# A change to a kernel

A Trainium2 kernel in Tile. Each change is traced through the code before it is run; then its result is given, and at the end why.

## The inputs

From the reference program:

~~~python
D_MODEL = 1024
BATCH = 1
SEQ = 512
DEPTH = 1
N_META = 16
NORM_EPS = 1e-6
ATT_HEADS = 8
ATT_QK_DIM = 64
ATT_V_DIM = 2 * ATT_QK_DIM
ATT_QK_WIDTH = ATT_HEADS * 2 * ATT_QK_DIM
ATT_WIDTH = ATT_HEADS * ATT_V_DIM
Q_BLOCK = 128
DN_HEADS = 8
DN_K_DIM = 128
DN_V_DIM = 128
DN_KEY_WIDTH = DN_HEADS * DN_K_DIM
DN_WIDTH = DN_HEADS * DN_V_DIM
DN_CONV = 4
DN_CONV_CH = 2 * DN_KEY_WIDTH + DN_WIDTH
DN_CHUNK = 64
IN_SIZES = (ATT_QK_WIDTH, ATT_QK_WIDTH, ATT_WIDTH, ATT_WIDTH,
            DN_KEY_WIDTH, DN_KEY_WIDTH, DN_WIDTH, DN_WIDTH, DN_HEADS, DN_HEADS,
            D_MODEL, D_MODEL)
IN_DIM = sum(IN_SIZES)
kernel_name = 'hybrid_diffattn_gdn_block'
_drawn_inputs = setup_inputs
def setup_inputs(seed: int = 0) -> dict:
    key = jax.random.key(seed)
    ks = jax.random.split(key, 20)
    nrm = jax.random.normal
    dt = jnp.exp(jax.random.uniform(ks[8], (DEPTH, DN_HEADS)) * (math.log(0.1) - math.log(0.001))
                 + math.log(0.001))
    return {
        'x': nrm(ks[0], (BATCH, SEQ, D_MODEL), jnp.float32),
        'meta_tokens': nrm(ks[1], (N_META, D_MODEL), jnp.float32),
        'norm_w': 1.0 + 0.02 * nrm(ks[2], (DEPTH, D_MODEL), jnp.float32),
        'w_in': nrm(ks[3], (DEPTH, D_MODEL, IN_DIM), jnp.float32) * D_MODEL ** -0.5,
        'lambda_q1': 0.1 * nrm(ks[4], (DEPTH, ATT_QK_DIM), jnp.float32),
        'lambda_k1': 0.1 * nrm(ks[5], (DEPTH, ATT_QK_DIM), jnp.float32),
        'lambda_q2': 0.1 * nrm(ks[6], (DEPTH, ATT_QK_DIM), jnp.float32),
        'lambda_k2': 0.1 * nrm(ks[7], (DEPTH, ATT_QK_DIM), jnp.float32),
        'attn_norm_w': 1.0 + 0.02 * nrm(ks[9], (DEPTH, ATT_V_DIM), jnp.float32),
        'conv_w': nrm(ks[10], (DEPTH, DN_CONV, DN_CONV_CH), jnp.float32) * DN_CONV ** -0.5,
        'a_log': jnp.log(jax.random.uniform(ks[11], (DEPTH, DN_HEADS), jnp.float32, 1.0, 16.0)),
        'dt_bias': dt + jnp.log(-jnp.expm1(-dt)),
        'dn_norm_w': 1.0 + 0.02 * nrm(ks[12], (DEPTH, DN_V_DIM), jnp.float32),
        'w_branch_attn': nrm(ks[13], (DEPTH, ATT_WIDTH, D_MODEL), jnp.float32) * ATT_WIDTH ** -0.5,
        'w_branch_delta': nrm(ks[14], (DEPTH, DN_WIDTH, D_MODEL), jnp.float32) * DN_WIDTH ** -0.5,
        'w_out': nrm(ks[15], (DEPTH, D_MODEL, D_MODEL), jnp.float32) * D_MODEL ** -0.5,
        'final_norm_w': 1.0 + 0.02 * nrm(ks[16], (D_MODEL,), jnp.float32),
    }
def setup_inputs(seed=0):
    import zlib
    import numpy as np
    out = dict(_drawn_inputs(seed))
    spreads = {}
    factors = {'norm_w': 3.842,
     'lambda_k1': 7.321,
     'lambda_q2': 7.785,
     'lambda_k2': 2.936,
     'attn_norm_w': 8.0,
     'dn_norm_w': 8.0,
     'final_norm_w': 2.856}
    for name, (base, spread) in spreads.items():
        noise = np.random.default_rng([zlib.crc32(name.encode()), seed]).standard_normal(out[name].shape)
        drawn = base * np.exp(spread * noise) if base else spread * noise
        out[name] = __import__('jax').numpy.asarray(drawn.astype(out[name].dtype))
    for name, factor in factors.items():
        out[name] = (out[name] * factor).astype(out[name].dtype)
    return out
~~~

## The kernel

This version passes the check below. Parts that the changes do not touch are left out, as marked.

~~~python
from contextlib import ExitStack
import numpy as np
import concourse.bass as bass
import concourse.tile as tile
from concourse import mybir
from concourse.masks import make_identity
from concourse._compat import with_exitstack
F32 = mybir.dt.float32
F32R = mybir.dt.float32r
BF16 = mybir.dt.bfloat16
AF = mybir.ActivationFunctionType
ALU = mybir.AluOpType
AX = mybir.AxisListType
PSUM = bass.MemoryType.PSUM
P = 128
D = 1024
KB = D // P
NM = 16
SEQ = 512
L = NM + SEQ
H = 8
NC = SEQ // P
EPS = 1e-6
LAM_INIT = 0.2
NEG = -1e30
COL = dict(aq=0, ak=1024, av=2048, az=3072, dq=4096, dk=5120, dv=6144, dz=7168, db=8192, ga=8208, gd=9232)
AHEAD = 4
# ... lines 28 to 40 left out
ORDER = dense_order()
PASSES = ((0, 0), (0, 1), (1, 0))
BANKS = dict(pd=2, pat=2, pdl=2)
ALL_BANKS = 6
PE, DVE, ACT, POOL, SP = "PE", "DVE", "ACT", "POOL", "SP"
SLOTS = dict(raw=3, w=2, wo=4, psc=1, xp=2, y=2, kT=2, qT=2, ktd=2, vr=2, E=2, eg=1, AT=2, MT=2, sc=2, km=1,
             ts=1, msub=1, TT=1, aq=2, ak=1, vT=1, vs=1, e=4, pT=2, pm=2, ao=1, br=8, th=4)
COLD = 10500
class Task:
    def __init__(self, gen, rank, time, src):
        self.gen, self.rank, self.time, self.src, self.want, self.slot = gen, rank, time, src, (), 0
        self.issued = None
class Plan:
    HOP = {PE: 200, DVE: 130, ACT: 140, POOL: 90, SP: 0}
    def __init__(self, slots, kinds, banks):
        self.free = dict.fromkeys((PE, DVE, ACT, POOL, SP), 0.0)
        self.slots = {k: [(0.0, SP, i) for i in range(n)] for k, n in slots.items()}
        self.slots["bank"] = [(0.0, SP, i) for i in range(banks)]
        self.kinds = dict(kinds)
        self.events, self.tasks = {}, []
        self.task, self.engine, self.end, self.arrival = None, None, 0.0, 0.0
        self.dma = self.hwdge = 0.0
    def here(self):
        if self.arrival:
            return self.arrival, SP
        return (self.end, self.engine) if self.engine else (self.task.time, self.task.src)
    def spawn(self, gen, rank=None):
        time, src = self.here() if self.task else (0.0, SP)
        self.tasks.append(Task(gen, self.task.rank if rank is None else rank, time, src))
    def done(self, event):
        self.events[event] = self.here()
    def give(self, slots, which=0):
        if slots in self.kinds:
            self.kinds[slots] += 1
            slots = "bank"
        self.slots[slots].append((*self.here(), which))
    def spend(self, engine, ns):
        if self.task is None:
            self.free[engine] += ns
        else:
            assert engine == self.engine, (engine, self.engine)
            self.end += ns
    def transfer(self, nbytes):
        begin = self.end if self.engine else 0.0
        self.hwdge = max(begin + 600, self.hwdge) + 460
        self.dma = max(self.dma, self.hwdge) + nbytes / 360 + 20
        self.arrival = self.dma + 900
    def resume(self, task, engine, begin):
        self.task, self.engine, self.end, self.arrival = task, engine, begin, 0.0
        task.want = next(task.gen, None)
        task.time, task.src = self.here()
        task.issued = self.end if self.arrival else None
        if engine:
            self.free[engine] = self.end
        if task.want is None:
            self.tasks.remove(task)
        self.task = self.engine = None
    def wait(self, task, since):
        if task.issued is not None and isinstance(task.want, tuple):
            task.time = task.issued
        task.time, task.src = max((task.time, task.src), since)
        self.resume(task, None, 0.0)
    def settle(self):
        moved = True
        while moved:
            moved = False
            for task in sorted(self.tasks, key=lambda t: t.rank):
                if task.want == ():
                    self.wait(task, (0.0, SP))
                elif isinstance(task.want, tuple):
# ... lines 111 to 116 left out
                    free.sort()
                    *since, task.slot = free.pop(0)
                    self.wait(task, tuple(since))
                elif task.want in self.events:
# ... lines 121 to 124 left out
    def run(self):
        self.settle()
        while self.tasks:
            best = None
            for task in self.tasks:
# ... lines 130 to 135 left out
                elif eng in (DVE, ACT):
                    t += 130
                key = max(t, self.free[eng]), task.rank
                if best is None or key < best[0]:
                    best = key, task
# ... lines 141 to 144 left out
    def __init__(self, n):
        self.n = n
    def event(self, j):
        return f"product {self.n}, {j}"
class Engine:
    def __init__(self, plan, name, real):
        self.plan, self.name, self.real = plan, name, real
    def __getattr__(self, op):
        real = getattr(self.real, op)
        def emit(*args, **kw):
            slow = 2 if self.name == PE and self.plan.end < COLD else 1
            self.plan.spend(self.name, self.time(op, args, kw) * slow)
            if op == "dma_start":
                o = kw["out"]
                self.plan.transfer(4 * int(np.prod(o.shape)))
            return real(*args, **kw)
        return emit
    def time(self, op, args, kw):
# ... lines 163 to 181 left out
        if self.name == ACT:
            return (51 if op == "copy" and psum else 94) + n / 1.2 + 50 * scalar + 93 * ("accum_out" in kw)
        if self.name == DVE:
            one = op in ("tensor_copy", "tensor_scalar", "tensor_scalar_mul", "tensor_scalar_add", "memset")
# ... lines 186 to 190 left out
def hybrid_block(ctx: ExitStack, tc: tile.TileContext, x, meta, wblk, wbd, wout, pcol, prow, out):
    nc = tc.nc
    plan = Plan(SLOTS, BANKS, ALL_BANKS)
    T, V, A, G, S = (Engine(plan, n, e) for n, e in
                     ((PE, nc.tensor), (DVE, nc.vector), (ACT, nc.scalar), (POOL, nc.gpsimd), (SP, nc.sync)))
    spawn, done = plan.spawn, plan.done
    ET = mybir.EngineType
    ctx.enter_context(tc.manual_schedule(engines={ET.PE, ET.DVE, ET.Activation, ET.Pool, ET.SP}))
    def pool(name, **kw):
        return ctx.enter_context(tc.tile_pool(name=name, bufs=1, **kw))
    uid = [0]
    def mk(pl, shape, dt, tag, bufs=None):
        uid[0] += 1
        kw = {} if bufs is None else {"bufs": bufs}
        return pl.tile(shape, dt, tag=tag, name=f"{tag}_{uid[0]}", **kw)
    cst, hnp, wp = pool("cst"), pool("hnp"), pool("wp")
    ps = pool("ps", space=PSUM)
    sctx, dctx, actx = ExitStack(), ExitStack(), ExitStack()
    sp = sctx.enter_context(tc.tile_pool(name="sp", bufs=1, side="right"))
    rp = pool("rp")
    dp = dctx.enter_context(tc.tile_pool(name="dp", bufs=1))
# ... lines 212 to 214 left out
    def bank(kind):
        return mk(ps, [P, 2, 512], F32, kind, SLOTS[kind]) if kind == "psc" else banks_[plan.task.slot]
    def give(kind, at=None):
        plan.give(kind, names_.index(at.tensor.name) if kind in BANKS else 0)
    def slot(pl, shape, dt, tag):
        return mk(pl, shape, dt, tag, SLOTS[tag])
    def const(shape, dt, name):
        return cst.tile(shape, dt, tag=name, name=name)
    ticks = {}
    def tick(event, n):
        ticks[event] = ticks.get(event, 0) + 1
        if ticks[event] == n:
            done(event)
    nwb = mk(sp, [P, D], F32, "nwb")
    mt = mk(sp, [P, 2 * P], F32, "mt")
    plan.free.update({ACT: 2000.0, DVE: 1000.0, POOL: 1200.0, SP: 630.0})
    ident = const([P, P], F32, "ident")
    make_identity(nc, ident)
    mhalf = const([P, 16], F32, "mhalf")
    V.memset(mhalf, -0.5)
    ones = const([P, P], F32, "ones")
    V.memset(ones, 1.0)
    same = mk(sp, [P, NM], F32, "same")
    samb = mk(sp, [P, KB, NM], F32, "samb")
    pc, pr = const([P, 106], F32, "pc"), mk(sp, [P, 272], F32, "pr")
    convw = pc[:, 0:96].rearrange("p (b j) -> p b j", j=4)
    identb, amask = const([P, P], BF16, "identb"), const([P, P], F32, "amask")
    upper, lower = (mk(sp, [P, P], F32, t) for t in ("upper", "lower"))
    blk16, upm = const([32, 32], F32, "blk16"), const([32, 32], F32, "upm")
    mmask = const([32, 4, 32], BF16, "mmask")
    rep16 = const([16, 32], F32, "rep16")
    phalf = const([P, 16], F32, "phalf")
    msub = mk(dp, [P, 32, 32], F32, "msub")
    wA, wD, nlam = (const([P, 1], F32, n) for n in ("wA", "wD", "nlam"))
    def constants():
        yield DVE
        V.tensor_reduce(out=same, in_=ident.rearrange("p (k t) -> p t k", t=NM), axis=AX.X, op=ALU.add)
        yield DVE
        V.tensor_copy(out=samb, in_=same.unsqueeze(1).broadcast_to([P, KB, NM]))
        done("same")
        yield POOL
        G.affine_select(out=upper, in_=ones, pattern=[[1, P]], base=0, channel_multiplier=-1,
                        compare_op=ALU.is_ge, fill=0.0)
        yield POOL
        G.affine_select(out=lower, in_=ones, pattern=[[-1, P]], base=0, channel_multiplier=1,
                        compare_op=ALU.is_ge, fill=0.0)
        b16 = blk16.rearrange("p (b t) -> p b t", t=16)
        yield POOL
        G.affine_select(out=b16, in_=ones[0:32, 0:32].rearrange("p (b t) -> p b t", t=16), pattern=[[-16, 2], [0, 16]],
                        base=0, channel_multiplier=1, compare_op=ALU.is_ge, fill=0.0)
        yield POOL
        G.affine_select(out=b16, in_=b16, pattern=[[16, 2], [0, 16]], base=15, channel_multiplier=-1,
                        compare_op=ALU.is_ge, fill=0.0)
        yield POOL
        G.memset(msub, 0.0)
        yield "x3"
        yield DVE
        V.tensor_copy(out=identb, in_=ident)
        yield DVE
        V.tensor_scalar(out=amask, in0=lower, scalar1=-1.0, scalar2=-NEG, op0=ALU.add, op1=ALU.mult)
        yield DVE
        V.tensor_tensor(out=upm, in0=blk16, in1=upper[0:32, 0:32], op=ALU.mult)
        for g in range(4):
            yield DVE
            V.tensor_scalar(out=mmask[:, g, :], in0=upm, scalar1=-1.0, scalar2=-NEG, op0=ALU.add, op1=ALU.mult)
        yield DVE
        V.tensor_copy(out=rep16[:, 0:16], in_=ident[0:16, 0:16])
        V.tensor_copy(out=rep16[:, 16:32], in_=ident[0:16, 0:16])
        V.memset(phalf, 0.5)
        yield "pc"
        yield DVE
        V.tensor_scalar_mul(out=wA, in0=pc[:, 104:105], scalar1=0.5 * (1.0 - LAM_INIT))
        V.tensor_scalar_mul(out=wD, in0=pc[:, 105:106], scalar1=0.5)
        lt = mk(sp, [P, 2, 64], F32, "lt")
        pl4 = pr[:, 0:256].rearrange("p (a b d) -> p a b d", a=2, b=2)
        yield DVE
        V.tensor_tensor(out=lt, in0=pl4[:, :, 0, :], in1=pl4[:, :, 1, :], op=ALU.mult)
        ls, le = mk(sp, [P, 2], F32, "ls"), mk(sp, [P, 2], F32, "le")
        yield DVE
        V.tensor_reduce(out=ls, in_=lt, axis=AX.X, op=ALU.add)
        yield ACT
        A.activation(out=le, in_=ls, func=AF.Exp)
        yield DVE
        V.tensor_tensor(out=nlam, in0=le[:, 1:2], in1=le[:, 0:1], op=ALU.subtract)
        yield DVE
        V.tensor_scalar_add(out=nlam, in0=nlam, scalar1=-LAM_INIT)
        done("const")
    weights = {}
    def split(n, raw):
        if n < len(ORDER) or n - len(ORDER) in (4, 5):
            kind, pl = "w", wp
        else:
            kind, pl = "wo", None
            yield "gp"
            pl = late["gp"]
        yield (kind,)
        yield ACT
        wh = mk(pl, [P, D], F32R, f"{kind}h", SLOTS[kind])
        A.copy(out=wh, in_=raw)
        wl = mk(pl, [P, D], F32R, f"{kind}l", SLOTS[kind])
        weights[n] = wh, wl
        done(f"wh{n}")
        yield DVE
        V.tensor_tensor(out=wl, in0=raw, in1=wh.bitcast(F32), op=ALU.subtract)
        give("raw")
        done(f"w{n}")
    def load_weights(n):
        yield ("raw",)
        yield SP
        raw = slot(wp, [P, D], F32, "raw")
        m = n - len(ORDER)
        S.dma_start(out=raw, in_=wblk[n] if m < 0 else wout[m // 4, :, m % 4 * D:m % 4 * D + D])
        spawn(split(n, raw), 0.3 if n < 2 else 0)
    xt = [mt[:, 0:P]] + [mk(sp, [P, D], F32, "xt", NC) for _ in range(NC)]
    wbr = mk(sp, [P, KB, 16], F32, "wbr")
    def loads():
        for n in range(1, NC + 1):
            yield SP
            S.dma_start(out=xt[n], in_=x[P * (n - 1):P * n, :])
            done(f"x{n}")
            if n == 1:
                yield SP
                S.dma_start(out=nwb, in_=prow[:, 1296:2320].broadcast_to([P, D]))
                done("nwb")
                yield SP
                S.dma_start(out=mt, in_=meta)
                done("x0")
            if n in (2, 3):
                yield from load_weights(n - 2)
        yield SP
        S.dma_start(out=pr, in_=prow[:, 0:272].broadcast_to([P, 272]))
        yield SP
        S.dma_start(out=pc, in_=pcol)
        done("pc")
        yield SP
        S.dma_start(out=wbr, in_=wbd)
        done("wbr")
        for n in range(2, len(ORDER) + 8):
            yield from load_weights(n)
    hn = [hnp.tile([P, KB, L], F32R, tag=t, name=t) for t in ("hnH", "hnL")]
    def normalise(n):
        yield f"x{n}"
        w = P if n == 0 else D
        ss, rs, dg = (mk(sp, [P, k], F32, t, 3) for k, t in ((1, "ss"), (1, "rs"), (P, "dg")))
        yield ACT
        A.activation(out=mk(sp, [P, D], F32, "sq", 1)[:, :w], in_=xt[n], func=AF.Square, accum_out=ss)
        def weigh():
            yield "nwb"
            yield DVE
            V.tensor_tensor(out=xt[n], in0=xt[n], in1=mt[:, P:2 * P] if n == 0 else nwb, op=ALU.mult)
            done(f"xw{n}")
        spawn(weigh())
        src = ss
        if n == 0:
            yield "same"
            yield ("pdl",)
            yield PE
            pt = bank("pdl")
            T.matmul(pt[:, 0:1], samb.rearrange("p k t -> p (k t)"), ss, start=True, stop=True)
            src = pt[:, 0:1]
        yield DVE
        V.tensor_scalar(out=ss, in0=src, scalar1=1.0 / D, scalar2=EPS, op0=ALU.mult, op1=ALU.add)
        if n == 0:
            give("pdl", pt)
        yield POOL
        G.tensor_tensor(out=rs, in0=ss, in1=mhalf[:, 0:1], op=ALU.pow)
        yield DVE
        V.tensor_scalar_mul(out=dg, in0=ident, scalar1=rs)
        yield f"xw{n}"
        def part(pt, dst):
            yield ACT
            A.copy(out=hn[0][dst], in_=pt)
            tick(f"hh{n}", 1 if n == 0 else 2)
            yield DVE
            V.tensor_tensor(out=hn[1][dst], in0=pt, in1=hn[0][dst].bitcast(F32), op=ALU.subtract)
            give("pat", pt)
            tick(f"hn{n}", 1 if n == 0 else 2)
        for hf in range(1 if n == 0 else 2):
            yield ("pat",)
            yield PE
            pt = bank("pat")
            if n == 0:
                T.matmul(pt[:, 0:P], xt[0], dg, start=True, stop=True)
                pt = pt[:, 0:P].rearrange("p (k t) -> p k t", t=NM)
                dst = (slice(None), slice(0, KB), slice(0, NM))
            else:
                pt = pt.rearrange("p (k t) -> p k t", t=P)
                for k in range(4):
                    T.matmul(pt[:, k, :], xt[n][:, (4 * hf + k) * P:(4 * hf + k + 1) * P], dg, start=True, stop=True)
                dst = (slice(None), slice(4 * hf, 4 * hf + 4), slice(NM + P * (n - 1), NM + P * n))
            spawn(part(pt, dst))
    FULL = [(0, 272), (272, 256)]
    BODY = [(NM, SEQ)]
    QSEG = [(12, 258), (270, 258)]
    SEGS = dict(dk=FULL, dv=FULL, dq=QSEG, ak=FULL, av=FULL)
# ... lines 410 to 415 left out
    def gates():
        yield "wbr"
        wbs = mk(sp, [P, KB, 2, 16], F32R, "wbs")
        yield ACT
        A.copy(out=wbs[:, :, 0, :], in_=wbr)
        yield DVE
        V.tensor_tensor(out=wbs[:, :, 1, :], in0=wbr, in1=wbs[:, :, 0, :].bitcast(F32), op=ALU.subtract)
        bdT = mk(sp, [32, L], F32, "bdT")
        for t0, nn in FULL:
            yield ("pat",)
# ... lines 426 to 438 left out
        pt = bank("pdl")
        bd = mk(sp, [P, 5, 16], F32, "bd")
        for n in range(5):
            t0 = NM + P * n if n < 4 else 0
            T.transpose(pt[:, 32 * n:32 * n + 32], bdT[:, t0:t0 + P], ident[0:32, 0:32])
        p4 = pt[:, 0:160].rearrange("p (n a c) -> p n a c", a=2, c=16)
        bl = mk(sp, [P, 5, 16], F32, "bl")
        yield DVE
        V.tensor_copy(out=bl, in_=p4[:, :, 1, :])
# ... lines 448 to 451 left out
        def gt(name, shape=(P, 5, 8)):
            return mk(sp, list(shape), F32, name)
        db = bd[:, :, 0:8]
        z, ab, e1, ge = gt("z"), gt("ab"), gt("e1"), gt("ge")
# ... lines 456 to 458 left out
        A.activation(out=ea, in_=pr[:, 256:264], func=AF.Exp)
# ... lines 460 to 477 left out
        yield DVE
        V.tensor_tensor(out=z, in0=bd[:, :, 8:16], in1=pr[:, 264:272].unsqueeze(1).broadcast_to([P, 5, 8]), op=ALU.add)
        yield DVE
        V.scalar_tensor_tensor(out=ab, in0=z, scalar=-1.0, in1=z, op0=ALU.mult, op1=ALU.max)
        yield ACT
        A.activation(out=u1, in_=ab, func=AF.Exp, scale=-1.0)
# ... lines 484 to 502 left out
        yield DVE
        V.scalar_tensor_tensor(out=g, in0=z, scalar=-1.0, in1=ea.unsqueeze(1).broadcast_to([P, 5, 8]), op0=ALU.mult,
                               op1=ALU.mult)
        yield "beta"
# ... lines 507 to 514 left out
        pt = bank("pdl")
        T.matmul(pt[:, 0:32], upper, gm4, start=True, stop=True)
        T.matmul(pt[:, 32:64], ones, gm4, start=True, stop=True)
        T.matmul(pt[0:32, 64:80], rep16, mv.rearrange("p k h -> p (k h)"), start=True, stop=True)
        yield DVE
        V.tensor_copy(out=flat(gc), in_=pt[:, 0:32])
        def decays():
            yield ACT
            A.activation(out=flat(egl), in_=pt[:, 32:64], func=AF.Exp)
            A.activation(out=egc, in_=gc, func=AF.Exp)
            yield DVE
            V.tensor_scalar_mul(out=negegc, in0=egc, scalar1=-1.0)
            V.tensor_tensor(out=flat(edl), in0=pt[:, 32:64], in1=flat(gc), op=ALU.subtract)
            yield ACT
            A.activation(out=edl, in_=edl, func=AF.Exp)
            tick("gates", 3)
            tick("pt", 2)
        spawn(decays())
        def rows():
            yield ("pdl",)
            yield PE
            p2 = bank("pdl")
            T.transpose(p2[0:32, 0:P], flat(gc), ident)
            gcT = gt("gcT", (32, P))
            yield DVE
            V.tensor_copy(out=gcT, in_=p2[0:32, 0:P])
            give("pdl", p2)
            yield SP
            S.dma_start(out=gcd, in_=gcT)
            tick("gates", 3)
        spawn(rows())
        msel = gt("msel", (32, 8, 2))
        yield DVE
        V.tensor_tensor(out=msel, in0=pt[0:32, 64:80].rearrange("p (x h) -> p x h", h=2),
                        in1=hsel.unsqueeze(1).broadcast_to([32, 8, 2]), op=ALU.mult)
        tick("pt", 2)
        yield DVE
# ... lines 552 to 554 left out
        yield DVE
        V.tensor_tensor(out=mr, in0=upm.unsqueeze(1).broadcast_to([32, 4, 32]),
                        in1=mg.unsqueeze(2).broadcast_to([32, 4, 32]), op=ALU.mult)
        yield ("pdl",)
        yield PE
# ... lines 560 to 568 left out
        A.activation(out=medl, in_=medl, func=AF.Exp)
# ... lines 570 to 572 left out
        T.matmul(p3[0:32, 0:128], identb[0:32, 0:32], mmask.rearrange("p g i -> p (g i)"), start=True, stop=False)
        T.matmul(p3[0:32, 0:128], ones[0:32, 0:32], mr.rearrange("p g i -> p (g i)"), start=False, stop=True)
        yield DVE
        V.tensor_tensor(out=Em, in0=p3[0:32, 0:128].rearrange("p (g i) -> p g i", i=32),
                        in1=mgc.unsqueeze(2).broadcast_to([32, 4, 32]), op=ALU.subtract)
        give("pdl", p3)
        yield ACT
        A.activation(out=Em, in_=Em, func=AF.Exp)
        yield "pt"
        give("pdl", pt)
        tick("gates", 3)
        yield "gates"
        sctx.close()
        late["ap"] = actx.enter_context(tc.tile_pool(name="ap", bufs=1, side="right"))
# ... lines 587 to 589 left out
        for t in late["pm"]:
            V.tensor_scalar_mul(out=t.rearrange("p a t -> p (a t)"), in0=ones[:, 0:96], scalar1=0.0)
        V.tensor_scalar_mul(out=late["vm"], in0=ones[0:96], scalar1=0.0)
        done("ap")
    od = [rp.tile([P, SEQ], F32, tag=f"od{h}", name=f"od{h}") for h in range(H)]
    oa = [rp.tile([P, SEQ], F32, tag=f"oa{h}", name=f"oa{h}") for h in range(H)]
    pair, att = {}, {}
    def chunk(c, o=NM):
        return slice(o + P * c, o + P * (c + 1))
# ... lines 599 to 601 left out
    def conv_silu(banks, chan, t_lo, dst_tag, tags=("pd", "pd")):
        n = L - t_lo
        yield ("xp",)
        which = plan.task.slot
        xp = xps[which]
        for j, tag in enumerate(tags):
            yield banks.event(j)
            yield ACT
            pd, t0, w = banks[j]
            A.copy(out=xp[:, 3 + t0:3 + t0 + w], in_=pd)
            if tag:
                give(tag, pd)
        yield ("y",)
        yt = slot(dp, [P, L], F32, "y")
        y = yt[:, :n]
        yield ACT
        A.activation(out=y, in_=xp[:, 3 + t_lo:3 + L], func=AF.Copy, scale=convw[:, chan, 3:4])
# ... lines 619 to 624 left out
        A.activation(out=th, in_=y, func=AF.Tanh, scale=0.5)
        dst = y
        if dst_tag:
            yield (dst_tag,)
            dst = slot(dp, [P, n], F32, dst_tag)
        yield DVE
        V.scalar_tensor_tensor(out=dst, in0=th, scalar=1.0, in1=y, op0=ALU.add, op1=ALU.mult)
        plan.give("xp", which)
        return dst, y
    def after_dk(h, banks, tags=("pd", "pd")):
        pair["k", h], _ = yield from conv_silu(banks, 8 + h, 0, "kT", tags)
        give("y")
        done(f"dk{h}")
    def after_dv(h, banks):
        pair["v", h], _ = yield from conv_silu(banks, 16 + h, 0, None)
        done(f"dv{h}")
    def after_dq(h, banks):
        pair["q", h], _ = yield from conv_silu(banks, h, NM, "qT")
        give("y")
        done(f"dq{h}")
    def after_gate(h, banks, dst, event):
        pd = banks[0][0]
        yield ("th",)
        yield ACT
        th = slot(rp, [P, SEQ], F32, "th")
        A.activation(out=th, in_=pd, func=AF.Tanh, scale=0.5)
        yield DVE
        V.scalar_tensor_tensor(out=dst, in0=th, scalar=1.0, in1=pd, op0=ALU.add, op1=ALU.mult)
        give("pd", pd)
        give("th")
        done(event)
    def after_aq(h, banks):
        pd = banks[0][0]
        yield ("aq",)
        q = slot(late["ap"], [P, 2, SEQ], F32R, "aq")
        for m, hi in enumerate((slice(0, 64), slice(64, 128))):
            lo = slice(64, 128) if m == 0 else slice(0, 64)
            yield ACT
            A.copy(out=q[hi, m, :], in_=pd[hi])
            yield DVE
            V.tensor_tensor(out=q[lo, m, :], in0=pd[hi], in1=q[hi, m, :].bitcast(F32), op=ALU.subtract)
# ... lines 666 to 668 left out
    def after_ak(h, banks):
        yield ("vT",)
        kT = slot(late["ap"], [P, L], F32, "vT")
        for j in range(2):
            yield banks.event(j)
            yield ACT
            pd, t0, w = banks[j]
            A.copy(out=kT[:, t0:t0 + w], in_=pd)
            give("pd", pd)
        yield ("ak",)
        k = slot(late["ap"], [P, 2, 2, L], F32R, "ak")
        for m, r in enumerate((slice(0, 64), slice(64, 128))):
            yield ACT
            A.copy(out=k[r, m, 0], in_=kT[r])
            yield DVE
            V.tensor_tensor(out=k[r, m, 1], in0=kT[r], in1=k[r, m, 0].bitcast(F32), op=ALU.subtract)
# ... lines 685 to 687 left out
            def move(o=o, r=r, m=m):
                yield POOL
                G.dma_start(out=k[o, m], in_=k[r, m])
                tick(f"ak{h}", 2)
            spawn(move())
        att["k", h] = k
    def after_av(h, banks):
        vm = late["vm"]
        yield ("vT",)
        vT = slot(late["ap"], [P, L], F32, "vT")
        for j in range(2):
            yield banks.event(j)
# ... lines 700 to 707 left out
        pt = bank("pat")
        T.transpose(pt[0:NM, 0:P], vT[:, 0:NM], ident)
        yield ACT
        A.copy(out=vm[0:NM], in_=pt[0:NM, 0:P])
        A.copy(out=vm[64:64 + NM], in_=pt[0:NM, 0:P])
# ... lines 713 to 717 left out
        pt = bank("pat").rearrange("p (n d) -> p n d", d=P)
# ... lines 719 to 721 left out
        A.copy(out=vs, in_=pt)
# ... lines 723 to 727 left out
    def delta_pair(gi):
# ... lines 729 to 738 left out
        def gc_row(h):
            return gcd.rearrange("(c h) t -> h c t", h=8)[h].unsqueeze(0).broadcast_to([P, NC, P])
# ... lines 741 to 761 left out
            def head():
                yield POOL
                G.tensor_copy(out=km[:, 16 * i:16 * i + 16], in_=k[:, 0:NM])
                tick(name("km"), 2)
# ... lines 766 to 778 left out
            def decayed():
                for c in range(NC):
                    yield ACT
                    A.activation(out=kd[i][:, c, :], in_=pt[:, c, :], func=AF.Copy, scale=edl[:, c, h:h + 1])
                give("pdl", pt)
                done(f"kd{h}")
# ... lines 785 to 787 left out
            def root():
                yield DVE
                V.tensor_scalar_mul(out=t4[:, :, vs_], in0=t4[:, :, kt_], scalar1=0.25)
                yield POOL
                G.tensor_tensor(out=t4[:, :, vs_], in0=t4[:, :, vs_], in1=phalf[:, 0:4], op=ALU.pow)
                done(f"vs{h}")
# ... lines 794 to 853 left out
                def evac(c2=c2, pg=pg):
                    for c in (c2, c2 + 1):
                        yield DVE
                        V.scalar_tensor_tensor(out=mt[i][:, c, :], in0=pg[:, c - c2, 0:P], scalar=sc[:, i, c, s_:s_ + 1],
                                               in1=E_[i][:, c, :], op0=ALU.mult, op1=ALU.mult)
                    tick(f"m{h}", 2)
                    yield DVE
                    V.tensor_tensor(out=at[i][:, c2:c2 + 2, :], in0=pg[:, :, P:2 * P], in1=E_[i][:, c2:c2 + 2, :], op=ALU.mult)
                    give("pdl", pg)
                    tick(f"a{h}", 2)
# ... lines 864 to 867 left out
                def put(b=b):
                    yield SP
                    S.dma_start(
                        out=scr[16 * i:16 * i + 16].rearrange("(c b) j i -> b j c i", b=4)[b],
                        in_=mt[i][32 * b:32 * b + 32, :, 32 * b:32 * b + 32])
                    tick(name("scr"), 9)
# ... lines 874 to 927 left out
            def rest():
                yield DVE
                V.tensor_tensor(out=ms[:, 2:3], in0=ms[:, 1:2], in1=medl[:, gi:gi + 1], op=ALU.mult)
                yield DVE
                V.tensor_scalar_mul(out=ms[:, 4:6], in0=hsel, scalar1=ms[:, 2:3])
                done(name("ms"))
                yield name("mp")
                give("pdl", pt)
# ... lines 936 to 956 left out
            def fetch(o=o):
                yield SP
                S.dma_start(out=msub[o:o + 33], in_=scr)
                tick(name("msub"), 2)
# ... lines 961 to 972 left out
            def put(o=o):
                yield SP
                S.dma_start(out=scrt[:, :, 16 * o:16 * o + 16], in_=ts_[64 * o:64 * o + 33])
                tick(name("scrt"), 2)
# ... lines 977 to 982 left out
        TT = slot(dp, [P, 8, P], F32, "TT")
        t64 = mk(dp, [P, 8, 64], F32, "t64", 1)
        xs = mk(dp, [P, 8, 32], F32, "xs", 1)
        def clear():
            yield POOL
            G.memset(TT, 0.0)
            G.memset(t64[0:32, :, 32:64], 0.0)
            done(name("clear"))
# ... lines 991 to 1019 left out
        S_ = {}
        spawn(meta_state())
        yield SP
        S.dma_start(out=td, in_=scrt[0:32].rearrange("(x b) i j -> (b i) x j", b=4))
# ... lines 1024 to 1027 left out
        def diagonal():
            yield name("clear")
            yield name("tdt")
            for b in (1, 0, 3, 2):
                yield ACT
                A.copy(out=TT[sl[b], :, sl[b]], in_=tdt[sl[b]])
                done(name(f"diag{b}"))
            yield ACT
            A.copy(out=t64[0:32, :, 0:32], in_=td[0:32])
            yield ACT
            A.copy(out=t64[32:64, :, 32:64], in_=td[32:64])
            done(name("t64"))
# ... lines 1040 to 1048 left out
            def evac(b=b):
                dst, src = xs[sl[b]], px[sl[b], 0:256].rearrange("p (x j) -> p x j", j=32)
                if b == 1:
                    yield DVE
                    V.tensor_copy(out=dst, in_=src)
                else:
                    yield ACT
                    A.copy(out=dst, in_=src)
                tick(name("px"), 2)
# ... lines 1058 to 1064 left out
        py = pb.rearrange("p (s x j) -> p s x j", s=2, j=32)
# ... lines 1066 to 1070 left out
        def low():
            yield DVE
            V.tensor_scalar_mul(out=t64[32:64, :, 0:32], in0=py[32:64, 1], scalar1=-1.0)
            tick(name("levels"), 2)
# ... lines 1075 to 1099 left out
        def steps(i):
# ... lines 1101 to 1126 left out
                def output(c=c, pk=pk, u=u, state=state):
                    yield PE
                    T.matmul(pk[:, 3 * P:4 * P], q[:, chunk(c, 0)], state, start=True, stop=False)
                    T.matmul(pk[:, 3 * P:4 * P], at[i][:, c, :], u, start=False, stop=True)
                    if c == NC - 1:
                        give("qT")
                    yield ACT
                    A.copy(out=o[:, c, :], in_=pk[:, 3 * P:4 * P])
                    give("pdl", pk)
                    tick(f"o{h}", NC)
# ... lines 1137 to 1159 left out
            yield DVE
            V.tensor_tensor(out=o, in0=o, in1=co.unsqueeze(2).broadcast_to([P, NC, P]), op=ALU.mult)
            yield f"dz{h}"
            yield ("pdl",)
# ... lines 1164 to 1181 left out
    def attention(h):
# ... lines 1183 to 1186 left out
        q, k, vs = att["q", h], att["k", h], att["v", h]
        o, l0 = slot(ap, [P, NC, P], F32, "ao"), mk(ap, [P, NC], F32, "l0", 2)
        def scores(dst, i, m, c0, w):
            T.matmul(dst, q[:, m, chunk(i, 0)], k[:, m, 0, c0:c0 + w], start=True, stop=False)
            T.matmul(dst, q[:, m, chunk(i, 0)], k[:, m, 1, c0:c0 + w], start=False, stop=True)
        def combine(i, st, es):
            N = NM + P * (i + 1)
# ... lines 1194 to 1200 left out
            yield ("pm",)
            which = plan.task.slot
            pm = late["pm"][which]
            yield ACT
            A.copy(out=pm[:, 0:2, 0:NM], in_=es[0][:, 0:NM].unsqueeze(1).broadcast_to([P, 2, NM]))
            yield DVE
            V.tensor_tensor(out=pm[:, 2, 0:NM], in0=es[0][:, 0:NM], in1=pm[:, 0, 0:NM].bitcast(F32), op=ALU.subtract)
            yield ("pT",)
            pT, pmT = slot(ap, [P, NC, P], F32, "pT"), mk(ap, [96, P], F32R, "pmT", SLOTS["pT"])
            yield ("pat",)
            yield PE
# ... lines 1212 to 1217 left out
            if i % 2:
                yield ACT
                A.copy(out=dst, in_=pt[:, :w])
            else:
                yield DVE
# ... lines 1223 to 1229 left out
            yield ACT
            A.copy(out=pmT, in_=po[0:96, P:2 * P])
            yield PE
            T.matmul(po[:, 0:P], pmT, late["vm"], start=True, stop=False)
# ... lines 1234 to 1236 left out
            yield ACT
            A.copy(out=o[:, i, :], in_=po[:, 0:P])
            give("pat", po)
            tick(f"ao{h}", NC)
        for i in range(NC):
            N = NM + P * (i + 1)
# ... lines 1243 to 1247 left out
            if N <= 512:
# ... lines 1249 to 1254 left out
                V.tensor_tensor(out=sc[:, :, N - P:N], in0=sc[:, :, N - P:N],
                                in1=amask.unsqueeze(1).broadcast_to([P, 2, P]), op=ALU.add)
                yield DVE
                V.tensor_reduce(out=st[:, 0:2], in_=sc[:, :, :N], axis=AX.X, op=ALU.max)
# ... lines 1259 to 1288 left out
        yield ("e",)
        sq = slot(ap, [P, L], F32, "e")[:, :SEQ].rearrange("p (c d) -> p c d", d=P)
        ss = mk(ap, [P, NC], F32, "ass", 2)
        yield ACT
        A.activation(out=sq, in_=o, func=AF.Square)
# ... lines 1294 to 1304 left out
        yield DVE
        V.tensor_tensor(out=o, in0=o, in1=ss.unsqueeze(2).broadcast_to([P, NC, P]), op=ALU.mult)
        yield f"az{h}"
        yield ("pat",)
        yield PE
        pt = bank("pat")
# ... lines 1311 to 1318 left out
    def again(tag, dt=F32):
        uid[0] += 1
        return rp.tile([P, SEQ], dt, tag=tag, name=f"{tag}_{uid[0]}")
    AFTER = dict(dk=after_dk, dv=after_dv, dq=after_dq, aq=after_aq, ak=after_ak, av=after_av)
    parts, th_, m1, mg = {}, {}, {}, {}
    def branch(h, of, name):
        yield f"{'od' if name == 'yd' else 'oa'}{h}"
        yield "fp"
        yield ("br",)
        hi, lo = (mk(late["fp"], [P, SEQ], F32R, t, SLOTS["br"]) for t in ("brH", "brL"))
        yield ACT
        A.copy(out=hi, in_=of[h])
        yield DVE
        V.tensor_tensor(out=lo, in0=of[h], in1=hi.bitcast(F32), op=ALU.subtract)
        parts[name, h] = hi, lo
        done(f"{name}/{h}")
    def after_sigmoid(c, banks):
        pd = banks[0][0]
        yield ("th",)
        yield ACT
        th = slot(rp, [P, SEQ], F32, "th")
        A.activation(out=th, in_=pd, func=AF.Tanh, scale=0.5)
        give("pd", pd)
        th_[c] = th
    def after_branch(name, c, banks):
# ... lines 1344 to 1358 left out
        yield ACT
        A.copy(out=hi, in_=m1[c])
        yield DVE
        V.tensor_tensor(out=lo, in0=m1[c], in1=hi.bitcast(F32), op=ALU.subtract)
        mg[c] = hi, lo
        done(f"mg{c}")
    def first_products():
# ... lines 1366 to 1372 left out
        for hb, (t0, nn) in enumerate(FULL):
            for n in range(2):
# ... lines 1375 to 1387 left out
                else:
                    give("w")
    def dense():
        yield from first_products()
        for n, (name, i) in list(enumerate(ORDER))[2:]:
            yield f"w{n}"
            w = weights[n]
            if name in ("yd", "ya"):
                for h in range(H):
                    yield f"{name}/{h}"
            banks = Banks(n)
            for t0, nn in SEGS.get(name, BODY):
                yield ("pd",)
                pd = None
                for k in range(KB):
                    yield PE
                    pd = bank("pd")[:, :nn] if k == 0 else pd
                    for m, (a, b) in enumerate(PASSES):
                        rhs = parts[name, k][b] if name in ("yd", "ya") else hn[b][:, k, t0:t0 + nn]
                        T.matmul(pd, w[a][:, k * P:(k + 1) * P], rhs, start=k == 0 and m == 0, stop=k == KB - 1 and m == 2)
                done(banks.event(len(banks)))
                banks.append((pd, t0, nn))
                if len(banks) > 1:
                    continue
                if name in AFTER:
                    spawn(AFTER[name](i, banks), 1)
                elif name in ("dz", "az"):
                    spawn(after_gate(i, banks, (od if name == "dz" else oa)[i], f"{name}{i}"), 1)
                elif name in ("gd", "ga"):
                    spawn(after_sigmoid(i, banks), 1)
                else:
                    spawn(after_branch(name, i, banks), 1)
            give("w")
            if name in ("yd", "ya"):
                tick(name, KB)
                if i == KB - 1:
                    for _ in range(H):
                        give("br")
        yield "gp"
        gp = late["gp"]
        fnw, xr = late["fnw"], late["xr"]
        fin = [mk(gp, [P, 5], F32, "ssq", NC) for _ in range(NC)]
        for hf in range(2):
            for tb in range(NC):
                cuts = (0, 256, 512) if hf == 1 and tb == NC - 1 else (0, 512)
                for c, (c0, c1) in enumerate(zip(cuts, cuts[1:])):
                    tag = ("pd", "pat")[(tb + c) % 2]
                    yield (tag,)
                    pd = None
                    for k in range(KB):
                        n = len(ORDER) + 4 * hf + k // 2
                        yield f"w{n}"
                        yield f"mg{k}"
                        yield PE
                        pd = pd or bank(tag)
                        o = k % 2 * 512
                        for m, (a, b) in enumerate(PASSES):
                            T.matmul(pd[:, 0:c1 - c0], mg[k][a][:, tb * P:(tb + 1) * P], weights[n][b][:, o + c0:o + c1],
                                     start=k == 0 and m == 0, stop=k == KB - 1 and m == 2)
                        if hf == 0 and tb == NC - 1 and k % 2:
                            give("wo")
                    spawn(finish(hf, tb, c0, c1, pd, tag, fin[tb], fnw, xr), 1)
    def finish(hf, tb, c0, c1, pd, tag, ssq, fnw, xr):
        t = xr[hf, tb][:, c0:c1]
        col = hf + c0 // 256
        yield f"xr{hf}{tb}"
        yield DVE
        V.scalar_tensor_tensor(out=t, in0=pd[:, 0:c1 - c0], scalar=0.5, in1=t, op0=ALU.mult, op1=ALU.add)
        give(tag, pd)
        yield ("th",)
        yield ACT
        A.activation(out=slot(rp, [P, SEQ], F32, "th")[:, 0:c1 - c0], in_=t, func=AF.Square, accum_out=ssq[:, col:col + 1])
        give("th")
        def weigh():
            yield DVE
            V.tensor_tensor(out=t, in0=t, in1=fnw[hf][:, c0:c1], op=ALU.mult)
            tick(f"fw{tb}", 3 if tb == NC - 1 else 2)
        spawn(weigh(), 2)
# ... lines 1466 to 1475 left out
            def scale(o):
                t = xr[o, tb]
                if o == 0:
                    yield ACT
                    A.activation(out=t, in_=t, func=AF.Copy, scale=ssq[:, 4:5])
                else:
                    yield DVE
                    V.tensor_scalar_mul(out=t, in0=t, scalar1=ssq[:, 4:5])
                yield SP
                S.dma_start(out=out[tb * P:(tb + 1) * P, 512 * o:512 * o + 512], in_=t)
            for o in range(2):
                spawn(scale(o))
        else:
            yield DVE
            V.scalar_tensor_tensor(out=ssq[:, 3:4], in0=ssq[:, col:col + 1], scalar=1.0 / D, in1=ssq[:, 3:4],
                                   op0=ALU.mult, op1=ALU.add)
    def pools():
        yield "delta"
        dctx.close()
        late["fp"] = pool("fp", reuse_waits="tile")
        done("fp")
        yield "att"
        actx.close()
        late["gp"] = pool("gp", side="right", reuse_waits="tile")
        done("gp")
        late["fnw"], late["xr"] = [], {}
        for hf in range(2):
            yield SP
            t = mk(late["gp"], [P, 512], F32, "fnw", 2)
            S.dma_start(out=t, in_=prow[:, 272 + 512 * hf:784 + 512 * hf].broadcast_to([P, 512]))
            late["fnw"].append(t)
            for tb in range(NC):
                yield SP
                t = mk(late["gp"], [P, 512], F32, "xr", 2 * NC)
                S.dma_start(out=t, in_=x[tb * P:(tb + 1) * P, 512 * hf:512 * hf + 512])
                late["xr"][hf, tb] = t
                done(f"xr{hf}{tb}")
    def branches():
        for h in range(H):
            spawn(branch(h, od, "yd"))
        yield "yd"
        for h in range(H):
            spawn(branch(h, oa, "ya"))
    def deltas():
        for gi in range(H // 2):
            spawn(delta_pair(gi))
            yield "ap"
    for task, rank in ((loads(), 0), (constants(), 5), (gates(), 0.6), (deltas(), 0), (branches(), 1), (pools(), 0), (dense(), 4)):
        spawn(task, rank)
    for n, rank in ((1, 0), (0, 0.1), (2, 0.2), (3, 0.4), (4, 0.5)):
        spawn(normalise(n), rank)
    for h in range(H):
        spawn(attention(h), 2)
    plan.run()
def layout(inputs):
    f = {k: np.asarray(v) for k, v in inputs.items()}
    w_in = f["w_in"][0]
    def cols(w, c0):
        return w[:, c0:c0 + P].reshape(KB, P, P).transpose(1, 0, 2).reshape(P, D)
    blocks = []
    for name, i in ORDER:
        if name == "yd":
            blocks.append(cols(f["w_branch_delta"][0], P * i))
        elif name == "ya":
            blocks.append(cols(f["w_branch_attn"][0], P * i))
        else:
            blocks.append(cols(w_in, COL[name] + P * i))
    wbd = w_in[:, COL["db"]:COL["db"] + 16].reshape(KB, P, 16).transpose(1, 0, 2)
    wout = f["w_out"][0].reshape(KB, P, 2, 512).transpose(2, 1, 0, 3).reshape(2, P, KB * 512)
    conv = f["conv_w"][0].reshape(4, 24, P).transpose(2, 1, 0).reshape(P, 96)
    pcol = np.concatenate([conv, f["norm_w"][0].reshape(KB, P).T, f["attn_norm_w"][0].reshape(P, 1),
                           f["dn_norm_w"][0].reshape(P, 1)], axis=1)
    mtok = f["meta_tokens"].reshape(NM, KB, P).transpose(1, 0, 2).reshape(P, P)
    meta = np.concatenate([mtok, np.repeat(f["norm_w"][0].reshape(KB, P), NM, axis=0)], axis=1)
    prow = np.concatenate([f["lambda_q1"][0], f["lambda_k1"][0], f["lambda_q2"][0], f["lambda_k2"][0],
                           f["a_log"][0], f["dt_bias"][0], f["final_norm_w"], f["norm_w"][0]]).reshape(1, 2320)
    return {"x": f["x"][0], "meta": meta, "wblk": np.stack(blocks), "wbd": wbd, "wout": wout,
            "pcol": pcol, "prow": prow}
def kernel(**inputs):
    import concourse.bacc as _bacc
    from concourse.bass_utils import run_bass_kernel_spmd as _run
    nc = _bacc.Bacc("TRN2", target_bir_lowering=False, num_devices=1)
    arrays, args = {}, []
    for name, a in layout(inputs).items():
        a = np.ascontiguousarray(a)
        arrays[f"in_{name}_dram"] = a
        args.append(nc.dram_tensor(f"in_{name}_dram", a.shape, mybir.dt.from_np(a.dtype), kind="ExternalInput").ap())
    args.append(nc.dram_tensor("out_0_dram", (SEQ, D), F32, kind="ExternalOutput").ap())
    with tile.TileContext(nc) as tc:
        hybrid_block(tc, *args)
    r = _run(nc, [arrays], core_ids=[0])
    return r.results[0]["out_0_dram"].reshape(1, SEQ, D)
~~~

## The check

Each version is built for the chip and then run in the instruction-level simulator with its race detector on. The run must end, and the outputs must be finite and agree with the reference within bounds. A version can fail by a data race, a semaphore race, a deadlock, NaN or inf, wrong values, a read of memory that it has not written, or a refusal by the build. The simulator fills memory that was never written with NaN and refuses most reads of bytes that still belong to an earlier tile. Tile gives a tile its slot at its first write; tiles of one tag take their slots in the order in which the code first writes them, while other ready work may be reordered; a deadlock over slots is found when the kernel is built. The race detector takes semaphore waits and drains, with what follows from them, as order. Queue order serves between TensorE's matmuls and transposes, except in the row-tile case below; on another engine it does not order a compute instruction's write after an earlier compute instruction's read, whatever the distance. It also counts as data races, when nothing orders them, two engines on one PSUM bank and 32-partition quadrant, reads included; two matmuls from different row tiles of one tiling mode into one bank and quadrant; and two Pool instructions in which different Q7 cores both read or both write the same 16 partitions, the cores being counted from each operand's start partition. A wait on an engine's compute instruction covers its earlier compute instructions. Most reads of SBUF or PSUM bytes last written under another tensor's name are refused, padding included.

## Change 1, to the kernel above

~~~diff
--- before.py
+++ after.py
@@ -267,7 +267,6 @@
                         compare_op=ALU.is_ge, fill=0.0)
         yield POOL
         G.memset(msub, 0.0)
-        yield "x3"
         yield DVE
         V.tensor_copy(out=identb, in_=ident)
         yield DVE
@@ -327,15 +326,27 @@
         spawn(split(n, raw), 0.3 if n < 2 else 0)
     xt = [mt[:, 0:P]] + [mk(sp, [P, D], F32, "xt", NC) for _ in range(NC)]
     wbr = mk(sp, [P, KB, 16], F32, "wbr")
+    def norm_row():
+        yield ("raw",)
+        yield SP
+        nrow = slot(wp, [P, D], F32, "raw")[0:1, :]
+        S.dma_start(out=nrow, in_=prow[:, 1296:2320])
+        for hf in range(2):
+            yield ("pdl",)
+            yield PE
+            pt = bank("pdl")
+            T.matmul(pt, ones[0:1, :], nrow[:, 512 * hf:512 * hf + 512], start=True, stop=True)
+            yield ACT
+            A.copy(out=nwb[:, 512 * hf:512 * hf + 512], in_=pt)
+            give("pdl", pt)
+        give("raw")
+        done("nwb")
     def loads():
         for n in range(1, NC + 1):
             yield SP
             S.dma_start(out=xt[n], in_=x[P * (n - 1):P * n, :])
             done(f"x{n}")
             if n == 1:
-                yield SP
-                S.dma_start(out=nwb, in_=prow[:, 1296:2320].broadcast_to([P, D]))
-                done("nwb")
                 yield SP
                 S.dma_start(out=mt, in_=meta)
                 done("x0")
@@ -1520,7 +1531,7 @@
         for gi in range(H // 2):
             spawn(delta_pair(gi))
             yield "ap"
-    for task, rank in ((loads(), 0), (constants(), 5), (gates(), 0.6), (deltas(), 0), (branches(), 1), (pools(), 0), (dense(), 4)):
+    for task, rank in ((norm_row(), 0), (loads(), 0), (constants(), 5), (gates(), 0.6), (deltas(), 0), (branches(), 1), (pools(), 0), (dense(), 4)):
         spawn(task, rank)
     for n, rank in ((1, 0), (0, 0.1), (2, 0.2), (3, 0.4), (4, 0.5)):
         spawn(normalise(n), rank)
~~~

### Trace

1. The hunks in order.
 - `constants` loses `yield "x3"`, the gate before the DVE work on `identb`, `amask`, `upm`, `mmask`, `rep16` and `phalf`.
 - `norm_row` is new. It touches tag `raw` (3 slots in `wp`), kind `pdl` in two trips of one bank, `ones[0:1, :]`, and `nwb` columns 0:512 and 512:1024.
 - `loads` loses the broadcast DMA into `nwb` and its `done("nwb")`.
 - The spawn list gains `norm_row()` at rank 0, in first place.

2. Does removing `yield "x3"` expose an unwritten operand? `ident` is written by `make_identity` before any task runs. `lower`, `upper` and `blk16` are written by the `G.affine_select` lines earlier in the same generator, so they are traced before their readers. Across Pool and DVE, Tile adds the semaphore waits from the access history. The steps behind the removed gate can only move earlier, and the later gate `yield "pc"` stays. A reader elsewhere that relied on these constants being traced by then sees them no later on that account. `x3` is still signalled by `done(f"x{n}")` and `normalise(3)` still waits on it, so nothing hangs on the removed wait.

3. Shapes of the row load. `slot(wp, [P, D], F32, "raw")[0:1, :]` is [1, 1024] on partition 0. `prow[:, 1296:2320]` is 1024 columns of a (1, 2320) array. The layout places 256 lambda values, 8, 8, 1024 of `final_norm_w` and then `norm_w`, so `norm_w` starts at 256+16+1024 = 1296. That is the same range as the removed broadcast, in F32 on both sides, so SP issues it without a cast.

4. The matmul. `T.matmul(pt, ones[0:1, :], nrow[:, 512 * hf:512 * hf + 512], ...)` has K=1, M=128 and N=512. The result is `ones.T @ row`, so every one of 128 partitions receives 1.0 times the row. Both operands start on partition 0 in SBUF and both are F32. The output is 512 fp32, 2 KiB, exactly one bank, as the Trainium skill's PSUM page allows. Is `bank("pdl")` really [P, 512]? Its creation is among omitted lines. Printed uses settle the width: `pt.rearrange("p (k t) -> p k t", t=P)` is followed by k of 0 to 3, and `bank("pat")` is viewed as n by 128 and copied whole. A bare tile as an output operand appears in `V.memset(ones, 1.0)`, and `give("pdl", pt)` is called on an unsliced bank in `gates`. `time` is omitted; nothing printed shows it rejecting a bare bank.

5. Accumulation bits. Each trip uses `start=True, stop=True`, so the bits are cleared over the bank and the data overwritten on all 128 partitions. Stale contents do not matter. Nothing else has an open group there, because the bank was taken through `yield ("pdl",)`.

6. The two trips by hand.
 - hf=0: `pdl` is taken, PE writes a bank, ACT copies it to `nwb[:, 0:512]`, and `give("pdl", pt)` follows.
 - hf=1: a `pdl` is taken again, perhaps the same bank, PE reads row columns 512:1024, and ACT fills `nwb[:, 512:1024]`.
 `plan.task.slot` is set by the tuple wait and is unchanged through `yield PE`, so `bank` picks the granted bank. If the bank recurs, the second matmul is a write after ACT's read. Tile orders that with a semaphore, since the bank tile carries its access history. The same wait covers the next user, including one whose matmul sits in another row tile. K=1 from partition 0 therefore creates no pair of row tiles in flight in one bank.

7. Values. The multiplier is 1.0 in fp32 and K has one term. Operands are plain `F32`, not `F32R`, so no rounded copy is made. `norm_w` is about 3.8 in size, and any error of the fp32 product would be far below one that the check notices.

8. Who reads `nwb`, and after what? `weigh` does `yield "nwb"` and then multiplies `xt[n]` by the full [P, D]. `done("nwb")` comes after the second ACT copy, so both halves are traced before the first reader. For n=0 the product uses `mt[:, P:2 * P]`, yet the event wait is still met. No other printed line reads `nwb`. DVE's read against ACT's write is a cross-engine dependency covered by Tile.

9. Raw slots. Could the order of release block? Tag order is now: row, weight 0, weight 1, weight 2. With three slots, weight 2 must wait for one `give("raw")`, where previously it had the third slot free. If Tile hands that tile the row's slot, the row's last reader must not stand behind something that needs weight 2.
 - Row in the plan: `transfer` gives an arrival near 2.6 us. But the next want is the tuple `("pdl",)`, and `wait` sets `task.time = task.issued`, so PE is offered the work even earlier, at about 0.7 us. The two matmuls and two ACT copies then finish within a few microseconds, ACT starting at 2000.
 - Weight 0: its 512 KiB transfer queues behind `x1`, `mt` and `x2`. At roughly 1.5 us each for the large ones it arrives near 8 us, followed by an ACT copy and a DVE subtraction.
 So the row is given back first, and its PE reads are traced before weight 2's DMA. Parts of `settle` and `run` are omitted, but either choice of slot leaves the row's readers earlier on PE.

10. Can those readers be stuck at runtime? The first matmul needs the row DMA, issued first on SP, and the DVE memset of `ones`, traced before `plan.run()`. The second needs at most, beyond that, a bank freed by ACT, whose copy waits only for PE. None depends on a later SP item. The optimistic PE time makes PE idle on the DMA but forms no cycle. DMA completion is waited for by semaphore, not by queue place.

11. Reuse of the raw slot. The row tile writes only partition 0, and the matmul reads only that partition, so no unwritten byte is read. The following weight DMA writes all 128 partitions under its own name before `A.copy(out=wh, in_=raw)`. Its overwrite of partition 0 waits for the release, which depends on both matmuls and on the row DMA.

12. Banks as plan resources. `norm_row` holds at most one of the two `pdl` and returns it before asking again. `normalise(0)` also needs one `pdl`; at worst it waits for a copy. `gates` starts after `wbr`, much later. No hold-and-wait on the banks arises in `norm_row`. SBUF does not grow, because `raw` keeps 3 slots and `nwb` keeps its size.

13. Weighing. No certain fault was found, and no possible one survived. The riskiest new access is weight 2's DMA into the slot last holding the row, closed by the `give("raw")` after the second matmul and by Tile's release on all accessors. What remains is the changed global emission order through omitted planner lines. The forecast is that the version should pass.

Verdict before the run: it passes the check (chance of passing: 88 in 100).

### Result

The version passed the check.

## Why change 1 passed

A near version was refused by the build:

~~~text
ValueError: Not enough space for pool "dp" with 65.28125 kb per partition, max_allocated=0 in MemoryType.SB. There was 61.65625 kb per partition left
  Pool allocated at kernel.py:211
  line 1576, in kernel: hybrid_block(tc, *args)
~~~

From that version to this one:

~~~diff
--- before.py
+++ after.py
@@ -327,7 +327,9 @@
     xt = [mt[:, 0:P]] + [mk(sp, [P, D], F32, "xt", NC) for _ in range(NC)]
     wbr = mk(sp, [P, KB, 16], F32, "wbr")
-    nrow = mk(sp, [1, D], F32, "nrow")
     def norm_row():
-        yield "nrow"
+        yield ("raw",)
+        yield SP
+        nrow = slot(wp, [P, D], F32, "raw")[0:1, :]
+        S.dma_start(out=nrow, in_=prow[:, 1296:2320])
         for hf in range(2):
             yield ("pdl",)
@@ -338,9 +340,7 @@
             A.copy(out=nwb[:, 512 * hf:512 * hf + 512], in_=pt)
             give("pdl", pt)
+        give("raw")
         done("nwb")
     def loads():
-        yield SP
-        S.dma_start(out=nrow, in_=prow[:, 1296:2320])
-        done("nrow")
         for n in range(1, NC + 1):
             yield SP
@@ -1532,5 +1532,5 @@
             spawn(delta_pair(gi))
             yield "ap"
-    for task, rank in ((loads(), 0), (norm_row(), 0), (constants(), 5), (gates(), 0.6), (deltas(), 0), (branches(), 1), (pools(), 0), (dense(), 4)):
+    for task, rank in ((norm_row(), 0), (loads(), 0), (constants(), 5), (gates(), 0.6), (deltas(), 0), (branches(), 1), (pools(), 0), (dense(), 4)):
         spawn(task, rank)
     for n, rank in ((1, 0), (0, 0.1), (2, 0.2), (3, 0.4), (4, 0.5)):
~~~

SBUF space was the tightest place. In the near version `nrow = mk(sp, [1, D], F32, "nrow")` added its own tag to `sp`. A one-partition tile still costs its row length in the per-partition budget: 1024 × 4 bytes = 4 KiB. The message says pool `dp` needed 65.28125 KiB and 61.65625 KiB was left, so it was short by 3.625 KiB. Without that tile 65.65625 KiB is left, 0.375 KiB to spare. The shortfall and the limit come from the message, the tile size from the code.

This version writes `nrow = slot(wp, [P, D], F32, "raw")[0:1, :]`. Tag `raw` already holds 3 slots of [P, D] F32, so no byte is added.

The borrowed slot needs care, which the near version's message does not test. `give("raw")` follows the second trip, so the plan hands the slot on only after both matmuls are traced, and Tile orders the next weight's DMA after them. Each `nwb` half is written before `done("nwb")`, ahead of `yield "nwb"` in `weigh`. The run ended with correct values in the simulator; the chip was not run.

The trace in hindsight. The forecast was right. Step 12 decided the space question: "SBUF does not grow, because `raw` keeps 3 slots". It made no total, and the near version shows how thin the margin was for pool `dp`, 0.375 KiB. Steps 9 to 11 closed the slot reuse. Step 4 rested on printed uses of `bank`, whose tiles are created in left-out lines, and on the left-out `time`. Step 9 leaned on partly omitted `settle` and `run`; the pass settles that this order builds and ends, and that the bare bank is accepted.

To carry over. When a change stages a small row in SBUF, charge its full row bytes per partition even for a [1, D] tile, and check whether it takes a new tag or borrows an existing slot that is given back after its last reader.
